# Placement of the delta-net convolutions in the vector engine's sliding-window attention loop

A Trainium2 kernel in raw Bass, reviewed for correctness before it was run.

## The reference

~~~python
import numpy as np
import jax
import jax.numpy as jnp
from jax import lax
D_MODEL = 1024
BATCH = 1
SEQ = 512
DEPTH = 2
SWA_Q_HEADS = 8
SWA_KV_HEADS = 2
SWA_HEAD_DIM = 64
WINDOW = 128
ROT_DIM = SWA_HEAD_DIM // 4
ROPE_THETA = 500000.0
GDN_HEADS = 4
GDN_HEAD_DIM = 128
CONV_K = 4
GDN_CHUNK = 64
RET_HEADS = 4
RET_QK_DIM = 256
RET_V_DIM = 512
RET_CHUNK = 128
XPOS_THETA = 10000.0
N_GROUPS = 4
EXPERTS_PER_GROUP = 8
N_EXPERTS = N_GROUPS * EXPERTS_PER_GROUP
TOP_K = 2
D_EXPERT = 512
MOE_BLOCK = 128
EPS = 1e-6
SWA_Q_W = SWA_Q_HEADS * SWA_HEAD_DIM
SWA_KV_W = SWA_KV_HEADS * SWA_HEAD_DIM
GDN_W = GDN_HEADS * GDN_HEAD_DIM
EVEN_SPLITS = (SWA_Q_W, SWA_KV_W, SWA_KV_W, 3 * GDN_W, GDN_W, GDN_HEADS, GDN_HEADS)
EVEN_IN = SWA_Q_W + 2 * SWA_KV_W + 4 * GDN_W + 2 * GDN_HEADS
EVEN_MIX = SWA_Q_W + GDN_W
RET_QK_W = RET_HEADS * RET_QK_DIM
RET_V_W = RET_HEADS * RET_V_DIM
ODD_SPLITS = (RET_QK_W, RET_QK_W, RET_V_W, RET_V_W)
ODD_IN = 2 * RET_QK_W + 2 * RET_V_W
ODD_MIX = RET_V_W
kernel_name = 'hybrid_swa_gdn_retention_hmoe'
def _split(t, sizes):
    cuts = np.cumsum(np.asarray(sizes))[:-1].tolist()
    return jnp.split(t, cuts, axis=-1)
def rms_norm(x, gain=None):
    xf = x.astype(jnp.float32)
    y = xf * lax.rsqrt(jnp.mean(jnp.square(xf), axis=-1, keepdims=True) + EPS)
    if gain is not None:
        y = y * gain.astype(jnp.float32)
    return y.astype(x.dtype)
def l2_norm(x):
    xf = x.astype(jnp.float32)
    return xf * lax.rsqrt(jnp.sum(xf * xf, axis=-1, keepdims=True) + EPS)
def partial_rope(x, pos):
    half = ROT_DIM // 2
    inv_freq = 1.0 / (ROPE_THETA ** (jnp.arange(half, dtype=jnp.float32) * 2.0 / ROT_DIM))
    ang = pos[:, None] * inv_freq[None, :]
    cos = jnp.cos(ang)[None, :, None, :].astype(x.dtype)
    sin = jnp.sin(ang)[None, :, None, :].astype(x.dtype)
    x1 = x[..., :half]
    x2 = x[..., half:ROT_DIM]
    return jnp.concatenate([x1 * cos - x2 * sin, x2 * cos + x1 * sin, x[..., ROT_DIM:]], axis=-1)
def xpos_rotate(x, pos):
    half = x.shape[-1] // 2
    freq = 1.0 / (XPOS_THETA ** jnp.linspace(0.0, 1.0, half, dtype=jnp.float32))
    ang = pos[:, None] * freq[None, :]
    cos = jnp.cos(ang)[None, :, None, :].astype(x.dtype)
    sin = jnp.sin(ang)[None, :, None, :].astype(x.dtype)
    x1 = x[..., 0::2]
    x2 = x[..., 1::2]
    return jnp.stack([x1 * cos - x2 * sin, x2 * cos + x1 * sin], axis=-1).reshape(x.shape)
def causal_depthwise_conv(x, w):
    k_len, ch = w.shape
    return lax.conv_general_dilated(x, w[:, None, :], window_strides=(1,), padding=[(k_len - 1, 0)],
                                    dimension_numbers=('NWC', 'WIO', 'NWC'), feature_group_count=ch)
def sliding_window_attention(q, k, v, sinks):
    bsz, s, hq, dh = q.shape
    hkv = k.shape[2]
    grp = hq // hkv
    n = s // WINDOW
    qb = q.reshape(bsz, n, WINDOW, hkv, grp, dh)
    def band(t):
        t = t.reshape(bsz, n, WINDOW, hkv, dh)
        prev = jnp.pad(t, ((0, 0), (1, 0), (0, 0), (0, 0), (0, 0)))[:, :-1]
        return jnp.concatenate([prev, t], axis=2)
    kb, vb = band(k), band(v)
    scores = jnp.einsum('bnqhgd,bnkhd->bhgnqk', qb, kb).astype(jnp.float32) * (dh ** -0.5)
    blk = jnp.arange(n)[:, None] * WINDOW
    qpos = blk + jnp.arange(WINDOW)[None, :]
    kpos = blk - WINDOW + jnp.arange(2 * WINDOW)[None, :]
    rel = qpos[:, :, None] - kpos[:, None, :]
    mask = (rel >= 0) & (rel < WINDOW) & (kpos[:, None, :] >= 0)
    scores = jnp.where(mask, scores, -jnp.inf)
    sink = jnp.broadcast_to(sinks.astype(jnp.float32).reshape(1, hkv, grp, 1, 1, 1), scores.shape[:-1] + (1,))
    probs = jax.nn.softmax(jnp.concatenate([scores, sink], axis=-1), axis=-1)[..., :-1]
    out = jnp.einsum('bhgnqk,bnkhd->bnqhgd', probs.astype(v.dtype), vb)
    return out.reshape(bsz, s, hq * dh)
def gated_delta_rule(q, k, v, beta, g):
    bsz, s, h, dk = q.shape
    dv = v.shape[-1]
    c = GDN_CHUNK
    n = s // c
    def to_chunks(t):
        t = t.reshape((bsz, n, c, h) + t.shape[3:])
        return jnp.moveaxis(t, 3, 1)
    q, k, v, beta, g = map(to_chunks, (q, k, v, beta, g))
    g = jnp.cumsum(g, axis=-1)
    incl = jnp.tril(jnp.ones((c, c), dtype=bool))
    strict = jnp.tril(jnp.ones((c, c), dtype=bool), -1)
    decay = jnp.exp(jnp.where(incl, g[..., :, None] - g[..., None, :], -jnp.inf))
    kb = k * beta[..., None]
    lower = jnp.where(strict, jnp.einsum('bhnid,bhnjd->bhnij', kb, k) * decay, 0.0)
    eye = jnp.eye(c, dtype=jnp.float32)
    t_inv = lax.linalg.triangular_solve(eye + lower, jnp.broadcast_to(eye, lower.shape),
                                        left_side=True, lower=True)
    u = t_inv @ (v * beta[..., None])
    w = t_inv @ (kb * jnp.exp(g)[..., None])
    intra = jnp.einsum('bhnid,bhnjd->bhnij', q, k) * decay
    q_dec = q * jnp.exp(g)[..., None]
    g_last = g[..., -1]
    k_dec = k * jnp.exp(g_last[..., None] - g)[..., None]
    xs = tuple(jnp.moveaxis(t, 2, 0) for t in (u, w, intra, q_dec, k_dec, jnp.exp(g_last)))
    def step(state, inp):
        u_c, w_c, a_c, qd_c, kd_c, gl_c = inp
        v_new = u_c - jnp.einsum('bhck,bhkv->bhcv', w_c, state)
        out = jnp.einsum('bhck,bhkv->bhcv', qd_c, state) + jnp.einsum('bhij,bhjv->bhiv', a_c, v_new)
        state = state * gl_c[..., None, None] + jnp.einsum('bhck,bhcv->bhkv', kd_c, v_new)
        return state, out
    state0 = jnp.zeros((bsz, h, dk, dv), jnp.float32)
    _, out = lax.scan(step, state0, xs)
    return jnp.transpose(out, (1, 0, 3, 2, 4)).reshape(bsz, s, h, dv)
def multiscale_retention(q, k, v):
    bsz, s, h, dk = q.shape
    dv = v.shape[-1]
    c = RET_CHUNK
    n = s // c
    log_gamma = jnp.log(1.0 - 2.0 ** (-5.0 - jnp.arange(h, dtype=jnp.float32)))
    idx = jnp.arange(c, dtype=jnp.float32)
    rel = idx[:, None] - idx[None, :]
    decay = jnp.exp(jnp.where(rel >= 0, rel * log_gamma[:, None, None], -jnp.inf))
    xi = jnp.exp((idx + 1.0) * log_gamma[:, None])[..., None]
    zeta = jnp.exp((c - 1.0 - idx) * log_gamma[:, None])[..., None]
    gamma_c = jnp.exp(c * log_gamma)[:, None, None]
    def to_chunks(t):
        return jnp.transpose(t.reshape(bsz, n, c, h, t.shape[-1]), (1, 0, 3, 2, 4))
    def step(state, inp):
        q_c, k_c, v_c = inp
        inner = jnp.einsum('bhik,bhjk->bhij', q_c, k_c) * decay
        out = jnp.einsum('bhij,bhjv->bhiv', inner, v_c) + jnp.einsum('bhik,bhkv->bhiv', q_c, state) * xi
        state = state * gamma_c + jnp.einsum('bhjk,bhjv->bhkv', k_c * zeta, v_c)
        return state, out
    state0 = jnp.zeros((bsz, h, dk, dv), jnp.float32)
    _, out = lax.scan(step, state0, (to_chunks(q), to_chunks(k), to_chunks(v)))
    return jnp.transpose(out, (1, 0, 3, 2, 4)).reshape(bsz, s, h, dv)
def attn_delta_mixer(h, pos, w_in, conv_w, a_log, dt_bias, q_gain, k_gain, sinks, gdn_gain, w_out):
    bsz, s, _ = h.shape
    aq, ak, av, bqkv, bz, ba, bb = _split(h @ w_in, EVEN_SPLITS)
    q = rms_norm(aq.reshape(bsz, s, SWA_Q_HEADS, SWA_HEAD_DIM), q_gain)
    k = rms_norm(ak.reshape(bsz, s, SWA_KV_HEADS, SWA_HEAD_DIM), k_gain)
    v = av.reshape(bsz, s, SWA_KV_HEADS, SWA_HEAD_DIM)
    y_a = sliding_window_attention(partial_rope(q, pos), partial_rope(k, pos), v, sinks)
    qkv = jax.nn.silu(causal_depthwise_conv(bqkv, conv_w))
    bq, bk, bv = jnp.split(qkv, 3, axis=-1)
    head_shape = (bsz, s, GDN_HEADS, GDN_HEAD_DIM)
    bq = l2_norm(bq.reshape(head_shape)) * (GDN_HEAD_DIM ** -0.5)
    bk = l2_norm(bk.reshape(head_shape))
    bv = bv.reshape(head_shape).astype(jnp.float32)
    beta = jax.nn.sigmoid(bb.astype(jnp.float32))
    g = -jnp.exp(a_log.astype(jnp.float32)) * jax.nn.softplus(ba.astype(jnp.float32) + dt_bias.astype(jnp.float32))
    o = gated_delta_rule(bq, bk, bv, beta, g)
    o = rms_norm(o, gdn_gain).astype(h.dtype) * jax.nn.silu(bz.reshape(head_shape))
    y_b = o.reshape(bsz, s, GDN_W)
    return jnp.concatenate([y_a, y_b], axis=-1) @ w_out
def retention_mixer(h, pos, w_in, w_out):
    bsz, s, _ = h.shape
    q, k, v, z = _split(h @ w_in, ODD_SPLITS)
    qk_shape = (bsz, s, RET_HEADS, RET_QK_DIM)
    q = xpos_rotate(q.reshape(qk_shape), pos).astype(jnp.float32)
    k = xpos_rotate(k.reshape(qk_shape), pos).astype(jnp.float32) * (RET_QK_DIM ** -0.5)
    v = v.reshape(bsz, s, RET_HEADS, RET_V_DIM).astype(jnp.float32)
    o = rms_norm(multiscale_retention(q, k, v)).astype(h.dtype).reshape(bsz, s, ODD_MIX)
    return (jax.nn.silu(z) * o) @ w_out
def hierarchical_moe(x, w_rg, b_rg, w_re, b_re, w_gate, w_up, w_down):
    bsz, s, d = x.shape
    xt = x.reshape(-1, d)
    n_tok = xt.shape[0]
    n_assign = n_tok * TOP_K
    grp_prob = jax.nn.softmax((xt @ w_rg).astype(jnp.float32) + b_rg.astype(jnp.float32), axis=-1)
    grp_p, grp_idx = lax.top_k(grp_prob, 1)
    exp_logits = ((xt @ w_re).astype(jnp.float32) + b_re.astype(jnp.float32)).reshape(n_tok, N_GROUPS, EXPERTS_PER_GROUP)
    exp_logits = exp_logits[jnp.arange(n_tok), grp_idx[:, 0]]
    exp_p, exp_idx = lax.top_k(jax.nn.softmax(exp_logits, axis=-1), TOP_K)
    gates = grp_p * exp_p / jnp.sum(exp_p, axis=-1, keepdims=True)
    expert_id = (grp_idx * EXPERTS_PER_GROUP + exp_idx).reshape(-1)
    token_id = jnp.repeat(jnp.arange(n_tok), TOP_K)
    order = jnp.argsort(expert_id)
    e_sorted = expert_id[order]
    tok_sorted = token_id[order]
    gate_sorted = gates.reshape(-1)[order]
    counts = jnp.bincount(expert_id, length=N_EXPERTS)
    start = jnp.cumsum(counts) - counts
    padded = (counts + MOE_BLOCK - 1) // MOE_BLOCK * MOE_BLOCK
    padded_end = jnp.cumsum(padded)
    dest = padded_end[e_sorted] - padded[e_sorted] + jnp.arange(n_assign) - start[e_sorted]
    n_rows = n_assign + N_EXPERTS * MOE_BLOCK
    n_blocks = n_rows // MOE_BLOCK
    x_rows = jnp.zeros((n_rows, d), x.dtype).at[dest].set(xt[tok_sorted])
    block_expert = jnp.minimum(jnp.searchsorted(padded_end, jnp.arange(n_blocks) * MOE_BLOCK, side='right'), N_EXPERTS - 1)
    def expert_block(args):
        xb, e = args
        hid = jax.nn.silu(xb @ w_gate[e]) * (xb @ w_up[e])
        return hid @ w_down[e]
    y_rows = lax.map(expert_block, (x_rows.reshape(n_blocks, MOE_BLOCK, d), block_expert)).reshape(n_rows, d)
    y = jnp.zeros((n_tok, d), x.dtype).at[tok_sorted].add(y_rows[dest] * gate_sorted[:, None].astype(x.dtype))
    return y.reshape(bsz, s, d)
def setup_inputs(seed: int = 0) -> dict:
    key = jax.random.key(seed)
    ks = jax.random.split(key, 24)
    f32 = jnp.float32
    n_even = (DEPTH + 1) // 2
    n_odd = DEPTH // 2
    def normal(k, shape, scale):
        return jax.random.normal(k, shape, f32) * scale
    def gain(k, shape):
        return 1.0 + 0.02 * jax.random.normal(k, shape, f32)
    dt = jnp.exp(jax.random.uniform(ks[5], (n_even, GDN_HEADS), f32, np.log(1e-3), np.log(1e-1)))
    return {
        'x': normal(ks[0], (BATCH, SEQ, D_MODEL), 1.0),
        'ln_mix_even': gain(ks[1], (n_even, D_MODEL)),
        'w_in_even': normal(ks[2], (n_even, D_MODEL, EVEN_IN), D_MODEL ** -0.5),
        'conv_w_even': normal(ks[3], (n_even, CONV_K, 3 * GDN_W), CONV_K ** -0.5),
        'a_log_even': jnp.log(jax.random.uniform(ks[4], (n_even, GDN_HEADS), f32, 1.0, 16.0)),
        'dt_bias_even': dt + jnp.log(-jnp.expm1(-dt)),
        'q_gain_even': gain(ks[6], (n_even, SWA_HEAD_DIM)),
        'k_gain_even': gain(ks[7], (n_even, SWA_HEAD_DIM)),
        'sinks_even': normal(ks[8], (n_even, SWA_Q_HEADS), 1.0),
        'gdn_gain_even': gain(ks[9], (n_even, GDN_HEAD_DIM)),
        'w_out_even': normal(ks[10], (n_even, EVEN_MIX, D_MODEL), EVEN_MIX ** -0.5),
        'ln_mix_odd': gain(ks[11], (n_odd, D_MODEL)),
        'w_in_odd': normal(ks[12], (n_odd, D_MODEL, ODD_IN), D_MODEL ** -0.5),
        'w_out_odd': normal(ks[13], (n_odd, ODD_MIX, D_MODEL), ODD_MIX ** -0.5),
        'ln_ffn': gain(ks[14], (DEPTH, D_MODEL)),
        'w_router_group': normal(ks[15], (DEPTH, D_MODEL, N_GROUPS), D_MODEL ** -0.5),
        'b_router_group': normal(ks[16], (DEPTH, N_GROUPS), 0.01),
        'w_router_expert': normal(ks[17], (DEPTH, D_MODEL, N_EXPERTS), D_MODEL ** -0.5),
        'b_router_expert': normal(ks[18], (DEPTH, N_EXPERTS), 0.01),
        'w_gate': normal(ks[19], (DEPTH, N_EXPERTS, D_MODEL, D_EXPERT), D_MODEL ** -0.5),
        'w_up': normal(ks[20], (DEPTH, N_EXPERTS, D_MODEL, D_EXPERT), D_MODEL ** -0.5),
        'w_down': normal(ks[21], (DEPTH, N_EXPERTS, D_EXPERT, D_MODEL), D_EXPERT ** -0.5),
    }
def reference(x, ln_mix_even, w_in_even, conv_w_even, a_log_even, dt_bias_even, q_gain_even, k_gain_even,
              sinks_even, gdn_gain_even, w_out_even, ln_mix_odd, w_in_odd, w_out_odd, ln_ffn,
              w_router_group, b_router_group, w_router_expert, b_router_expert, w_gate, w_up, w_down):
    pos = jnp.arange(x.shape[1], dtype=jnp.float32)
    for layer in range(DEPTH):
        i = layer // 2
        if layer % 2 == 0:
            x = x + attn_delta_mixer(rms_norm(x, ln_mix_even[i]), pos, w_in_even[i], conv_w_even[i],
                                     a_log_even[i], dt_bias_even[i], q_gain_even[i], k_gain_even[i],
                                     sinks_even[i], gdn_gain_even[i], w_out_even[i])
        else:
            x = x + retention_mixer(rms_norm(x, ln_mix_odd[i]), pos, w_in_odd[i], w_out_odd[i])
        x = x + hierarchical_moe(rms_norm(x, ln_ffn[layer]), w_router_group[layer], b_router_group[layer],
                                 w_router_expert[layer], b_router_expert[layer], w_gate[layer],
                                 w_up[layer], w_down[layer])
    return x
_drawn_inputs = setup_inputs
def setup_inputs(seed=0):
    import zlib
    import numpy as np
    out = dict(_drawn_inputs(seed))
    spreads = {}
    factors = {'k_gain_even': 2.751}
    for name, (base, spread) in spreads.items():
        noise = np.random.default_rng([zlib.crc32(name.encode()), seed]).standard_normal(out[name].shape)
        drawn = base * np.exp(spread * noise) if base else spread * noise
        out[name] = jnp.asarray(drawn.astype(out[name].dtype))
    for name, factor in factors.items():
        out[name] = (out[name] * factor).astype(out[name].dtype)
    return out
~~~

## The kernel before

This version passed the check below.

Parts that the change does not touch are left out, as marked.

~~~python
from contextlib import ExitStack
import numpy as np
import concourse.bass as bass
from concourse import mybir
F32 = mybir.dt.float32
F32R = mybir.dt.float32r
I32 = mybir.dt.int32
ALU = mybir.AluOpType
ACT = mybir.ActivationFunctionType
AX = mybir.AxisListType.X
P = 128
D = 1024
SEQ = 512
NT = SEQ // P
KT = D // P
EPS = 1e-6
BIG = 1e30
RING = 6
SLOT = 4096
AH, AKV, ADH = 8, 2, 64
AQK = AH + AKV
GH, GD, CONV, CH = 4, 128, 4, 64
LEVELS = 6
RH, RQ, RV = 4, 256, 512
NG, EPG, NE, DE = 4, 8, 32, 512
SLOTS = 64
NR = NG + NE
# ... lines 28 to 70 left out
def program(nc, x, ln_mix_even, w_in_even, conv_w_even, a_log_even, dt_bias_even, q_gain_even, k_gain_even,
# ... lines 72 to 79 left out
    with ctx:
        def sb(name, shape, dt=F32):
            return ctx.enter_context(nc.sbuf_tensor(name, shape, dt))
        def sem(name):
            return ctx.enter_context(nc.semaphore(name))
# ... lines 85 to 89 left out
        X = sb("X", [P, NT, D])
        XN, XN_r = sb_twin("XN", [P, NT, D])
        HT, HT_r = sb_twin("HT", [P, KT, SEQ])
        CE = sb("CE", [P, n_even])
# ... lines 94 to 97 left out
        WR = sb("WR", [P, KT, NR])
        br = sb("br", [P, NR])
        SCR_N = 12600
        CO_AT = SCR_N - n_odd
        SCR, SCR_r = sb_twin("SCR", [P, SCR_N])
        PARAMS = 16 * 7
        PB = [ctx.enter_context(nc.psum_tensor(f"bank{i}", [P, 512], F32)) for i in range(8)]
# ... lines 105 to 108 left out
        HTU = ring_r[:, 1, :].rearrange("p (k n) -> p k n", k=KT)
        HTU0 = ring_r[:, 4, :].rearrange("p (k n) -> p k n", k=KT)
        WU0 = ring_r[:, 5, :]
        WU = [ring_r[:, 5, :], ring_r[:, 0, :]]
# ... lines 113 to 163 left out
        RAW = RING // 2
# ... lines 165 to 183 left out
        S = {}
# ... lines 185 to 202 left out
        TR_OUT = (0, 8, 12, 20, 24)
# ... lines 204 to 296 left out
        SC = s_(AH * 256).rearrange("p (h n) -> p h n", h=AH)
        PT = s_(AH * 256).rearrange("p (h n) -> p h n", h=AH)
# ... lines 299 to 303 left out
        G_STAGES = dict(g_by_dve=("g_pre", "g_one", "g_gates", "g_left"), g_by_act=("g_exp", "g_ln"))
# ... lines 305 to 307 left out
        WUQ = ring_r[:, 3, :]
        E_GDN, E_OUT = 5, 5 + 4 * GH
# ... lines 310 to 330 left out
                act.wait_ge(sg("a_proj"), 4)
            else:
                act.wait_ge(*((sg("d_z"), h) if i == 3 else (sg("d_proj"), 3 * (h - 1) + i + 1)))
            act.copy(gdn_part(WU0, n), gdn_part(slot_of(c), n)).then_inc(sg("e_upper"), 1)
        def split_gdn_pool(pool, n):
            c = gdn_at[n // 4]
            pool.wait_ge(sg("e_upper"), E_GDN + n + 1)
            pool.tensor_tensor(gdn_part(ring_r[:, c % RING, :], n), gdn_part(slot_of(c), n), gdn_part(WU0, n).bitcast(F32), ALU.subtract).then_inc(sg("e_lower"), 1)
        def oute_part(i):
            return c_oute + i // 4, slice(i % 4 * SLOT // 4, (i % 4 + 1) * SLOT // 4)
        def split_oute_act(act, i):
            c, a = oute_part(i)
            act.wait_ge(sg("d_z"), GH)
            act.wait_ge(w_landed[c % RING], landed(c))
            act.copy(ring_r[:, 4 + i // 4, a], slot_of(c)[:, a]).then_inc(sg("e_upper"), 1)
        def split_oute_pool(pool):
            for i in range(8):
                c, a = oute_part(i)
                pool.wait_ge(sg("e_upper"), E_OUT + i + 1)
                pool.tensor_tensor(ring_r[:, c % RING, a], slot_of(c)[:, a], ring_r[:, 4 + i // 4, a].bitcast(F32), ALU.subtract).then_inc(sg("e_lower"), 1)
        def attn_pe(pe):
            for n in range(8):
                c, t = (c_kv, n) if n < 4 else (c_q, n - 4)
                if n >= 4:
                    pe.wait_ge(sg("a_proj_out"), n - 3)
                width = 264 if n < 4 else 512
                w = [a[:, 0:KT * width].rearrange("p (k n) -> p k n", k=KT) for a in (WU0 if n < 4 else WUQ, ring_r[:, c, :])]
                for k in range(KT):
                    if n % 4 == 0 and k % 2 == 0:
                        pe.wait_ge(sg("e_lower"), 1 if n == 0 else 2 + k // 2)
                    mm = split_mm(pe, PB[4 + n % 4][:, 0:width], [a[:, k, t * P:(t + 1) * P] for a in (HTU0, HT_r)], [a[:, k, :] for a in w], k == 0, k == KT - 1)
                mm.then_inc(sg("a_proj"), 1)
            pe.wait_ge(*g_stage("g_gates"))
            pe.wait_ge(params_in, PARAMS)
            pe.transpose(PB[2][:, 0:48], cwr[0:48, :], ident[0:48, 0:48]).then_inc(sg("d_cw"), 1)
            pe.matmul(PB[0][:, 0:16], const("cum"), g_val, start=True, stop=True)
            pe.matmul(PB[1][:, 0:16], const("chunk"), g_val, start=True, stop=True).then_inc(sg("g_cum"), 1)
            pe.wait_ge(sg("a_proj_out"), 8)
            for n in range(5):
                gproj_pe(pe, n)
            pe.wait_ge(sg("a_rope"), 1)
            pe.wait_ge(sg("d_conv_ready"), 1)
            for t in range(NT):
                b = PB[2 + t % 2]
                if t >= 2:
                    pe.wait_ge(sg("a_qt_out"), t - 1)
                for j in range(4):
                    pe.transpose(b[:, j * P:(j + 1) * P], QKv[:, t, j * P:(j + 1) * P], ident)
                pe.transpose(PB[6][:, t * P:(t + 1) * P], QKv[:, t, 512:640], ident).then_inc(sg("a_qt"), 1)
            for t in range(NT):
                if t == 0:
                    pe.wait_ge(sg("a_qt_out"), NT + 1)
                    pe.wait_ge(*g_stage("g_left"))
                lo = max(t - 1, 0) * P
                n = (t + 1) * P - lo
                if t:
                    pe.wait_ge(sg("a_masked"), 4 * t)
                for g in range(2):
                    for j in range(4):
                        h = 4 * g + j
                        mm = pe.matmul(PB[h // 2][:, (h % 2) * 256 + 256 - n:(h % 2) * 256 + 256], qT[64 * g:64 * g + 64, j, t * P:(t + 1) * P],
                                       kT[64 * g:64 * g + 64, lo:lo + n], start=True, stop=True)
                        if h % 2:
                            mm.then_inc(sg("a_scores"), 1)
                gproj_pe(pe, 5 + 3 * t)
                gproj_pe(pe, 6 + 3 * t)
                pe.wait_ge(sg("a_exp"), AH * (t + 1))
                for hp in range(4):
                    if hp == 1 or t + hp == 0:
                        g_left_bank(pe, 6 + 3 * t if hp else 2)
                    if hp >= 2:
                        pe.wait_ge(sg("a_pt_out"), 4 * t + hp - 1)
                    for h in (2 * hp, 2 * hp + 1):
                        for b in range(0 if t else 1, 2):
                            mm = pe.transpose(PB[4 + hp % 2][:, (h % 2) * 256 + b * P:(h % 2) * 256 + (b + 1) * P], SC[:, h, b * P:(b + 1) * P], ident)
                    mm.then_inc(sg("a_pt"), 1)
                for h in range(AH):
                    pe.wait_ge(sg("a_pt_out"), 4 * t + h // 2 + 1)
                    if t and h == 0:
                        pe.wait_ge(sg("a_y"), t)
                    for b in range(0 if t else 1, 2):
                        mm = pe.matmul(PB[6][:, h * 64:(h + 1) * 64], PT[:, h, b * P:(b + 1) * P],
                                       A1[:, t - 1 + b, 640 + 64 * (h // 4):704 + 64 * (h // 4)], start=(b == (0 if t else 1)), stop=(b == 1))
                mm.then_inc(sg("a_pv"), 1)
                gproj_pe(pe, 7 + 3 * t)
        def attn_act(act, step):
            for n in range(8):
                t = n % 4
                act.wait_ge(sg("a_proj"), n + 1)
                if n < 4:
                    act.copy(A1[:, t, 512:776], PB[4 + n % 4][:, 0:264]).then_inc(sg("a_proj_out"), 1)
                else:
                    act.copy(A1[:, t, 0:512].rearrange("p (j g d) -> p g j d", j=4, g=2),
                             PB[4 + n % 4][:, :].rearrange("p (g j d) -> p g j d", g=2, j=4)).then_inc(sg("a_proj_out"), 1)
                if n == 3:
                    for i in range(4):
                        split_gdn_act(act, i)
                    act.wait_ge(params_in, PARAMS)
                    act.wait_ge(*g_stage("g_pre"))
                    act.activation(g_e, g_abs, ACT.Exp, scale=-1.0)
                    act.activation(ea[:, 0:4], alog_b, ACT.Exp)
                    act.activation(beta.rearrange("p (t h) -> p t h", t=NT), A1[:, :, 772:776], ACT.Exp, scale=-1.0).then_inc(sg("g_by_act"), 1)
                    act.wait_ge(*g_stage("g_one"))
                    act.activation(g_sp, g_e, ACT.Ln).then_inc(sg("g_by_act"), 1)
            act.wait_ge(sg("a_proj_out"), 8)
            act.activation(sq_tmp, QKv, ACT.Square).then_inc(sg("a_sq"), 1)
            for n in range(5):
                gproj_act(act, n)
            for t in range(NT):
                act.wait_ge(sg("a_qt"), t + 1)
                act.copy(qT[:, :, t * P:(t + 1) * P], PB[2 + t % 2][:, :].rearrange("p (j q) -> p j q", j=4)).then_inc(sg("a_qt_out"), 1)
            act.copy(kT, PB[6][:, :]).then_inc(sg("a_qt_out"), 1)
            for n in range(3):
                gsilu_act(act, n)
            for t in range(NT):
                act.wait_ge(sg("a_max"), t + 1)
                w = slice(0, 256) if t else slice(P, 256)
                for h in range(AH):
                    act.activation(SC[:, h, w], SC[:, h, w], ACT.Exp, bias=a_nmax[:, h:h + 1], accum_out=a_sum[:, h:h + 1]).then_inc(sg("a_exp"), 1)
                act.activation(a_sink, a_sink, ACT.Exp).then_inc(sg("a_sinkexp"), 1)
                gsilu_act(act, 4 + 3 * t)
                gproj_act(act, 5 + 3 * t)
                gproj_act(act, 6 + 3 * t)
                gsilu_act(act, 5 + 3 * t)
                for hp in range(4):
                    act.wait_ge(sg("a_pt"), 4 * t + hp + 1)
                    o = PT[:, 2 * hp:2 * hp + 2, w]
                    act.copy(o, PB[4 + hp % 2][:, :].rearrange("p (h n) -> p h n", h=2)[:, :, w]).then_inc(sg("a_pt_out"), 1)
                gsilu_act(act, 6 + 3 * t)
                gproj_act(act, 7 + 3 * t)
        def attn_pool(pool, step):
            pool.wait_ge(sg("a_sums"), 1)
            step.then(pool.tensor_scalar(a_rs, a_ss, 1.0 / ADH, EPS, ALU.mult, ALU.add))
            pool.tensor_tensor(a_rs, a_rs, mhalf[:, 0:40], ALU.pow).then_inc(sg("a_rstd"), 1)
        def attn_dve(dve, step):
            dve.wait_ge(params_in, PARAMS)
            dve.wait_ge(sg("a_proj_out"), 4)
            gv = lambda a: a.rearrange("p (t h) -> p t h", t=NT)
            bh = lambda a: a[:, None, :].to_broadcast([P, NT, 4])
            step.then(dve.tensor_tensor(gv(g_raw), A1[:, :, 768:772], bh(dtb_b), ALU.add))
            step.then(dve.tensor_scalar(g_val, g_raw, -1.0, None, ALU.mult))
            dve.tensor_tensor(g_abs, g_val, g_raw, ALU.max).then_inc(sg("g_by_dve"), 1)
            step.then(dve.tensor_scalar(g_raw, g_raw, 0.0, None, ALU.max))
            dve.wait_ge(*g_stage("g_exp"))
            dve.tensor_scalar(g_e, g_e, 1.0, None, ALU.add).then_inc(sg("g_by_dve"), 1)
            step.then(dve.tensor_scalar(beta, beta, 1.0, None, ALU.add))
            step.then(dve.reciprocal(beta, beta))
            dve.wait_ge(*g_stage("g_ln"))
            step.then(dve.tensor_tensor(g_raw, g_raw, g_sp, ALU.add))
            dve.scalar_tensor_tensor(gv(g_val), gv(g_raw), -1.0, bh(ea[:, 0:4]), ALU.mult, ALU.mult).then_inc(sg("g_by_dve"), 1)
            dve.wait_ge(sg("d_cw"), 1)
            dve.tensor_copy(cw, PB[2][:, 0:48]).then_inc(sg("d_conv_ready"), 1)
            dve.wait_ge(sg("d_conv_ready"), 1)
            dve.wait_ge(sg("a_proj"), 8)
            dve.memset(xc[:, :, 0:3], 0.0).then_inc(sg("d_conv_ready"), 1)
            dve.wait_ge(sg("a_sq"), 1)
            dve.tensor_reduce(a_ss.rearrange("p (t h) -> p t h", t=NT), sq_tmp.rearrange("p t (h d) -> p t h d", d=ADH), AX, ALU.add).then_inc(sg("a_sums"), 1)
            dve.wait_ge(sg("a_rstd"), 1)
            dve.wait_ge(sg("a_proj_out"), 8)
            for t in range(NT):
                v = QKv[:, t, :].rearrange("p (h d) -> p h d", d=ADH)
                step(dve.tensor_tensor(v, v, a_rs[:, t * 10:(t + 1) * 10, None].to_broadcast([P, AQK, ADH]), ALU.mult))
            step.wait()
            step.then(dve.tensor_tensor(QKv, QKv, qk_gain[:, None, :].to_broadcast([P, NT, 640]), ALU.mult))
            x1 = [QKv[:, t, :].rearrange("p (h d) -> p h d", d=ADH)[:, :, 0:8] for t in range(NT)]
            x2 = [QKv[:, t, :].rearrange("p (h d) -> p h d", d=ADH)[:, :, 8:16] for t in range(NT)]
            rot = [[rt[:, a, t * 80:(t + 1) * 80].rearrange("p (h d) -> p h d", d=8) for t in range(NT)] for a in range(4)]
            for t in range(NT):
                cs = const("rcos")[:, None, t * 8:(t + 1) * 8].to_broadcast([P, AQK, 8])
                sn = const("rsin")[:, None, t * 8:(t + 1) * 8].to_broadcast([P, AQK, 8])
                step(dve.tensor_tensor(rot[0][t], x1[t], cs, ALU.mult))
                step(dve.tensor_tensor(rot[1][t], x2[t], sn, ALU.mult))
                step(dve.tensor_tensor(rot[2][t], x2[t], cs, ALU.mult))
                step(dve.tensor_tensor(rot[3][t], x1[t], sn, ALU.mult))
            step.wait()
            for t in range(NT):
                step(dve.tensor_tensor(x1[t], rot[0][t], rot[1][t], ALU.subtract))
                step(dve.tensor_tensor(x2[t], rot[2][t], rot[3][t], ALU.add))
            step.wait()
            dve.tensor_copy(rt[:, 0, 0:1], rt[:, 0, 0:1]).then_inc(sg("a_rope"), 1)
            dve.wait_ge(sg("g_cum"), 1)
            step(dve.tensor_copy(G_col, PB[0][:, 0:16]))
            step(dve.tensor_copy(GL_col, PB[1][:, 0:16]))
            step.wait()
            dve.tensor_tensor(GL_col, GL_col, G_col, ALU.subtract).then_inc(sg("g_by_dve"), 1)
            for n in range(3):
                gconv_dve(dve, n, step)
            for t in range(NT):
                w = slice(0, 256) if t else slice(P, 256)
                n = 256 if t else P
                for b in range(4):
                    dve.wait_ge(sg("a_scores"), 4 * t + b + 1)
                    dve.scalar_tensor_tensor(SC[:, 2 * b:2 * b + 2, w], PB[b][:, :].rearrange("p (h n) -> p h n", h=2)[:, :, w], ADH ** -0.5,
                                             const("window")[:, None, w].to_broadcast([P, 2, n]), ALU.mult, ALU.add).then_inc(sg("a_masked"), 1)
                dve.wait_ge(sg("a_masked"), 4 * (t + 1))
                step.then(dve.tensor_reduce(a_max, SC[:, :, w], AX, ALU.max))
                step.then(dve.tensor_tensor(a_max, a_max, sink_b, ALU.max))
                step(dve.tensor_tensor(a_sink, sink_b, a_max, ALU.subtract))
                step.wait()
                dve.tensor_scalar(a_nmax, a_max, -1.0, None, ALU.mult).then_inc(sg("a_max"), 1)
                for n in range(3):
                    gconv_dve(dve, 4 + 3 * t + n, step)
                dve.wait_ge(sg("a_exp"), AH * (t + 1))
                dve.wait_ge(sg("a_sinkexp"), t + 1)
                step.then(dve.tensor_tensor(a_rec, a_sum, a_sink, ALU.add))
                step.then(dve.reciprocal(a_rec, a_rec))
                dve.wait_ge(sg("a_pv"), t + 1)
                dve.tensor_tensor(XN[:, t, 0:512].rearrange("p (h d) -> p h d", h=AH), PB[6][:, :].rearrange("p (h d) -> p h d", h=AH),
                                  a_rec[:, :, None].to_broadcast([P, AH, ADH]), ALU.mult).then_inc(sg("a_y"), 1)
        t4 = lambda a: a.rearrange("p (t n) -> p t n", t=NT)
        r_ = Carve(ring[:, 0:2, :].rearrange("p a n -> p (a n)"), 2 * SLOT)
        CV = [r_(3 * 512).rearrange("p (s n) -> p s n", s=3) for _ in range(GH)]
        xc = r_(3 * 515).rearrange("p (s n) -> p s n", s=3)
        zs_at = lambda h: XN[:, :, 512 + h * GD:512 + (h + 1) * GD]
        def g_bank(n):
            return PB[(7, 5, 4, 7, 5)[n] if n < 5 else (7, 5, 7)[(n - 5) % 3]]
        def g_left_bank(eng, n):
            eng.wait_ge(*((sg("d_zs"), n // 4 + 1) if n % 4 == 3 else (sg("d_x"), 3 * (n // 4) + n % 4 + 1)))
        def gproj_pe(pe, n):
            if n >= 4 * GH:
                return
            h, s = n // 4, n % 4
            w = [a.rearrange("p (k s n) -> p k s n", k=KT, s=4)[:, :, s, :] for a in (WU0, ring_r[:, gdn_at[h] % RING, :])]
            pe.wait_ge(sg("e_lower"), E_GDN + n + 1)
            if n >= 3:
                g_left_bank(pe, max(m for m in range(n) if g_bank(m) is g_bank(n)))
            for k in range(KT):
                mm = split_mm(pe, g_bank(n)[:, :], [a[:, k, :] for a in w], (HTU0[:, k, :], HT_r[:, k, :]), k == 0, k == KT - 1)
            mm.then_inc(sg("d_z" if s == 3 else "d_proj"), 1)
        def gproj_act(act, n):
            if n >= 4 * GH:
                return
            h, s = n // 4, n % 4
            if s < 3:
                act.wait_ge(sg("d_proj"), 3 * h + s + 1)
                if n == 0:
                    act.wait_ge(sg("d_conv_ready"), 2)
                if h:
                    act.wait_ge(sg("d_conv"), 3 * (h - 1) + s + 1)
                act.copy(xc[:, s, 3:515], g_bank(n)[:, :]).then_inc(sg("d_x"), 1)
            else:
                act.wait_ge(sg("d_z"), h + 1)
                act.activation(zs_at(h), t4(g_bank(n)[:, :]), ACT.Silu).then_inc(sg("d_zs"), 1)
            split_gdn_act(act, n + 4)
        def gsilu_act(act, n):
            if n >= 4 * GH:
                return
            h, s = n // 4, n % 4
            if s < 3:
                act.wait_ge(sg("d_conv"), 3 * h + s + 1)
                act.activation(CV[h][:, s, :], CV[h][:, s, :], ACT.Silu).then_inc(sg("d_silu"), 1)
        def gconv_dve(dve, n, step):
            h, s = n // 4, n % 4
            if s == 3 or n >= 4 * GH:
                return
            o = CV[h][:, s, :]
            dve.wait_ge(sg("d_x"), 3 * h + s + 1)
            tap = lambda i: cw[:, i * 12 + 4 * s + h:i * 12 + 4 * s + h + 1]
            step.then(dve.tensor_scalar(o, xc[:, s, 0:512], tap(0), None, ALU.mult))
            for i in (1, 2):
                step.then(dve.scalar_tensor_tensor(o, xc[:, s, i:i + 512], tap(i), o, ALU.mult, ALU.add))
            dve.scalar_tensor_tensor(o, xc[:, s, 3:515], tap(3), o, ALU.mult, ALU.add).then_inc(sg("d_conv"), 1)
        s_.n = mixed
        hb_ = Carve(HT[:, :, :].rearrange("p k n -> p (k n)"), KT * SEQ)
        heads = []
        for u in range(2):
            def b512(u=u):
                return t4((hb_ if u and hb_.n + 512 <= hb_.size else s_)(512))
            w = dict(N1=b512(), nwT=b512(), e_dec=b512(), e_decT=b512(), eGB=b512(), Tm=b512(), TTm=b512(), Cm=b512(),
                     qd=b512(), kbg=b512(), kd=b512(), vb=b512(), og=b512(), VN=s_(128), St=s_(128),
                     n_ss=small(16), n_rs=small(16), o_ss=small(4), o_rs=small(4), bank=[PB[4 * u + i] for i in range(4)])
            heads.append(type("Head", (), w))
        pairs = [(2 * g, 2 * g + 1) for g in range(GH // 2)]
        def gb_bank(h):
            return heads[h % 2].bank[h // 2]
        def nth(h, n=0, of=1):
            return 2 * of * (h // 2) + 2 * n + h % 2 + 1
        def set_free(eng, h):
            if h < 2:
                eng.wait_ge(sg("a_y"), NT)
                eng.wait_ge(sg("d_z"), GH)
            else:
                eng.wait_ge(sg("d_v"), nth(h - 2, 2 * NT - 1, 2 * NT))
                eng.wait_ge(sg("d_o"), nth(h - 2, 2 * NT - 1, 2 * NT))
                eng.wait_ge(sg("d_oss"), nth(h - 2))
        def squares_at(h):
            H = heads[h % 2]
            return (H.N1, H.nwT) if h < 2 else (H.og, H.kd)
        def norm_col(h, s, t):
            return 8 * (h // 2) + 4 * s + t
        def gdn_norms_pe(pe):
            for h in range(GH):
                pe.wait_ge(sg("d_sq"), h + 1)
                for s in range(2):
                    for t in range(NT):
                        c = norm_col(h, s, t)
                        mm = pe.matmul(heads[h % 2].bank[1][:, c:c + 1], squares_at(h)[s][:, t, :], ones[:, 0:1], start=True, stop=True)
                mm.then_inc(sg("d_ss"), 1)
        def gdn_pe(pe):
            def pair_steps(pair):
                for n in range(2 * NT):
                    t, half = n // 2, (n % 2) * CH
                    r, m = slice(half, half + CH), n % 2
                    for h in pair:
                        H = heads[h % 2]
                        pe.matmul(H.bank[3 * m][r, 0:GD], H.TTm[:, t, r], H.vb[:, t, :], start=True, stop=False)
                        pe.wait_ge(sg("d_S"), nth(h, n, 2 * NT + 1))
                        pe.matmul(H.bank[3 * m][r, 0:GD], H.nwT[:, t, r], H.St, start=False, stop=True).then_inc(sg("d_v"), 1)
                        if n >= 2:
                            pe.wait_ge(sg("d_o_out"), nth(h, n - 2, 2 * NT))
                        pe.matmul(H.bank[1][r, m * GD:(m + 1) * GD], H.qd[:, t, r], H.St, start=True, stop=False)
                    for h in pair:
                        H = heads[h % 2]
                        pe.wait_ge(sg("d_v_out"), nth(h, n, 2 * NT))
                        pe.matmul(H.bank[2][:, 0:GD], H.kd[r, t, :], H.VN[r, :], start=True, stop=True).then_inc(sg("d_kv_new"), 1)
                        pe.matmul(H.bank[1][r, m * GD:(m + 1) * GD], H.e_decT[r, t, r], H.VN[r, :], start=False, stop=True).then_inc(sg("d_o"), 1)
            for pair in pairs:
                for h in pair:
                    if h == 0:
                        pe.wait_ge(sg("a_masked"), 4 * NT)
                    elif h == 1:
                        pe.wait_ge(sg("a_pt_out"), 4 * NT)
                        pe.wait_ge(sg("a_y"), NT)
                        g_left_bank(pe, 4 * GH - 1)
                    else:
                        pe.wait_ge(sg("d_v_out"), nth(h - 2, 2 * NT - 1, 2 * NT))
                        pe.wait_ge(sg("d_o_out"), nth(h - 2, 2 * NT - 1, 2 * NT))
                        pe.wait_ge(sg("d_S"), nth(h - 2, 2 * NT, 2 * NT + 1))
                    for t in range(NT):
                        mm = pe.matmul(gb_bank(h)[:, t * P:(t + 1) * P], g_val[:, 4 * t + h:4 * t + h + 1].to_broadcast([P, P]), const("cum"), start=True, stop=True)
                    mm.then_inc(sg("d_gb"), 1)
                if pair[0] == 0:
                    gdn_norms_pe(pe)
                for h in pair:
                    H = heads[h % 2]
                    pe.wait_ge(sg("d_rs"), h % 2 + 1)
                    for s in range(2):
                        for t in range(NT):
                            mm = pe.matmul(H.bank[2 + s][:, t * P:(t + 1) * P], H.n_rs[:, norm_col(h, s, t):norm_col(h, s, t) + 1].to_broadcast([P, P]), ident, start=True, stop=True)
                    mm.then_inc(sg("d_rb"), 1)
                for h in pair:
                    H, cv = heads[h % 2], CV[h]
                    pe.wait_ge(sg("d_qk"), nth(h))
                    pe.wait_ge(sg("d_egb"), nth(h))
                    if h >= 2:
                        pe.wait_ge(sg("d_y"), h - 1)
                    pe.wait_ge(sg("d_ss_out"), h % 2 + 1)
                    for t in range(NT):
                        mm = pe.matmul(H.bank[t // 2][:, (t % 2) * 256:(t % 2) * 256 + 256], cv[:, 1, t * P:(t + 1) * P], cv[:, 0:2, t * P:(t + 1) * P],
                                       start=True, stop=True)
                    mm.then_inc(sg("d_kk"), 1)
                    for s in range(2):
                        for t in range(NT):
                            mm = pe.transpose(H.bank[2 + s][:, t * P:(t + 1) * P], cv[:, 1 + s, t * P:(t + 1) * P], ident)
                    mm.then_inc(sg("d_kv"), 1)
                for lv in range(LEVELS):
                    for h in pair:
                        H = heads[h % 2]
                        pe.wait_ge(sg("d_T"), nth(h, lv, LEVELS))
                        for t in range(NT):
                            mm = pe.matmul(H.bank[0][:, t * P:(t + 1) * P], H.Cm[:, t, :], H.TTm[:, t, :] if lv else ident, start=True, stop=True)
                        mm.then_inc(sg("d_n1"), 1)
                    for h in pair if lv else ():
                        H = heads[h % 2]
                        pe.wait_ge(sg("d_n1_out"), nth(h, lv - 1, LEVELS - 1))
                        pe.wait_ge(sg("d_Tm"), nth(h, lv - 1, LEVELS - 1))
                        for t in range(NT):
                            mm = pe.matmul(H.bank[1][:, t * P:(t + 1) * P], H.Tm[:, t, :], H.N1[:, t, :], start=True, stop=True)
                        mm.then_inc(sg("d_tt"), 1)
                        if lv < LEVELS - 1:
                            if lv == 1:
                                pe.wait_ge(sg("d_scaled"), nth(h))
                            for t in range(NT):
                                mm = pe.matmul(H.bank[2][:, t * P:(t + 1) * P], H.N1[:, t, :], H.Tm[:, t, :], start=True, stop=True)
                            mm.then_inc(sg("d_t"), 1)
                for h in pair:
                    H = heads[h % 2]
                    pe.wait_ge(sg("d_inv"), nth(h))
                    for t in range(NT):
                        mm = pe.matmul(H.bank[3][:, t * P:(t + 1) * P], H.kbg[:, t, :], H.TTm[:, t, :], start=True, stop=True)
                    mm.then_inc(sg("d_w"), 1)
                for h in pair:
                    pe.wait_ge(sg("d_w_out"), nth(h))
                    pe.wait_ge(sg("d_qd"), nth(h))
                pair_steps(pair)
                for h in pair:
                    pe.wait_ge(sg("d_v_out"), nth(h, 2 * NT - 1, 2 * NT))
                    pe.wait_ge(sg("d_zs"), h + 1)
                    for t in range(NT):
                        mm = pe.transpose(heads[h % 2].bank[0][:, t * P:(t + 1) * P], zs_at(h)[:, t, :], ident)
                    mm.then_inc(sg("d_zt"), 1)
        def gdn_act(act, step):
            act.wait_ge(*g_stage("g_left"))
            act.activation(kd_scale, GL_col, ACT.Exp).then_inc(sg("d_eg"), 1)
            act.activation(eG, G_col, ACT.Exp).then_inc(sg("d_eg"), 1)
            act.wait_ge(sg("d_eg"), 2)
            for h in range(GH):
                act.wait_ge(sg("d_silu"), 3 * h + 3)
                set_free(act, h % 2)
                for s in range(2):
                    ins = act.activation(squares_at(h)[s], t4(CV[h][:, s, :]), ACT.Square)
                    if s == 0:
                        step.then(ins)
                ins.then_inc(sg("d_sq"), 1)
            for pair in pairs:
                for h in pair:
                    H = heads[h % 2]
                    act.wait_ge(sg("d_diff"), nth(h))
                    act.activation(H.eGB, t4(gb_bank(h)[:, :]), ACT.Exp).then_inc(sg("d_egb"), 1)
                    step(act.activation(H.e_dec, H.e_dec, ACT.Exp))
                    step.wait()
                    act.activation(H.e_decT, H.e_decT, ACT.Exp, scale=-1.0).then_inc(sg("d_dec"), 1)
                for h in pair:
                    H = heads[h % 2]
# ... lines 745 to 756 left out
                for lv in range(1, LEVELS):
                    for h in pair:
                        H = heads[h % 2]
# ... lines 760 to 763 left out
                for h in pair:
                    H = heads[h % 2]
                    act.wait_ge(sg("d_w"), nth(h))
                    act.activation(H.nwT, t4(H.bank[3][:, :]), ACT.Copy, scale=-1.0).then_inc(sg("d_w_out"), 1)
                for n in range(2 * NT):
                    t, half = n // 2, (n % 2) * CH
                    r, m = slice(half, half + CH), n % 2
                    for h in pair:
                        H = heads[h % 2]
                        act.wait_ge(sg("d_v"), nth(h, n, 2 * NT))
                        act.copy(H.VN[r, :], H.bank[3 * m][r, 0:GD]).then_inc(sg("d_v_out"), 1)
                    for h in pair:
                        H = heads[h % 2]
                        act.wait_ge(sg("d_o"), nth(h, n, 2 * NT))
                        act.copy(H.og[r, t, :], H.bank[1][r, m * GD:(m + 1) * GD]).then_inc(sg("d_o_out"), 1)
                for h in pair:
                    H = heads[h % 2]
# ... lines 781 to 787 left out
        def gdn_pool(pool, step):
# ... lines 789 to 794 left out
            for pair in pairs:
                if pair[0]:
                    split_oute_pool(pool)
                for h in pair:
                    H = heads[h % 2]
# ... lines 800 to 802 left out
        def gdn_dve(dve, step):
# ... lines 804 to 810 left out
            for pair in pairs:
                if pair[0]:
                    unit(pair)
                for h in pair:
                    H = heads[h % 2]
# ... lines 816 to 828 left out
                for h in pair:
                    H = heads[h % 2]
# ... lines 831 to 834 left out
                for h in pair:
                    H = heads[h % 2]
# ... lines 837 to 844 left out
                for h in pair:
                    H = heads[h % 2]
                    dve.wait_ge(sg("d_T"), nth(h, 0, LEVELS))
                    dve.tensor_tensor(H.Tm, bc("ident"), H.Cm, ALU.subtract).then_inc(sg("d_Tm"), 1)
                for h in pair:
                    H = heads[h % 2]
                    dve.wait_ge(sg("d_egb"), nth(h))
                    dve.tensor_tensor(H.qd, t4(CV[h][:, 0, :]), H.eGB, ALU.mult).then_inc(sg("d_qd"), 1)
                for lv in range(LEVELS):
                    for h in pair:
                        H = heads[h % 2]
# ... lines 856 to 860 left out
                    for h in pair:
                        H = heads[h % 2]
# ... lines 863 to 868 left out
                    for h in pair if 0 < lv < LEVELS - 1 else ():
                        H = heads[h % 2]
# ... lines 871 to 875 left out
                for n in range(2 * NT):
                    t, half = n // 2, (n % 2) * CH
                    for h in pair:
                        H = heads[h % 2]
# ... lines 880 to 882 left out
                for h in pair:
                    H = heads[h % 2]
# ... lines 885 to 890 left out
        YTU = SCR_r[:, mixed:mixed + 2 * 2048].rearrange("p (k n) -> p k n", k=KT)
# ... lines 892 to 934 left out
        PAIRS = NE // 2
        s_.n, s_.size = 0, CO_AT
        tg = lambda a: a.rearrange("p (t n) -> p t n", t=NT)
        OH = [tg(r32(s_(NT * P))) for _ in range(2)]
        XG, XTt = s_(D), s_(D).rearrange("p (k n) -> p k n", k=KT)
        SIL, HHT = s_(512), s_(4 * SLOTS)
        YU, YL = r32(s_(D)), r32(s_(D))
        OT = r32(s_(512))
        GSL = s_(2)
        XNU = HT_r[:, :, :].rearrange("p k n -> p (k n)").rearrange("p (t n) -> p t n", t=NT)
        LT = XG[:, 0:512]
        LG = tg(s_(NT * NR))
# ... lines 947 to 952 left out
        MM = tg(MMz[:, 0:NT * NE])
        cnt_f = s_(1)
        cnt = sb("cnt", [P, 1], I32)
        PER_LAYER = dict(logits=1, logitsT=1, logitsT_out=1, masks=1, counts=1, gdiff=1, ediff=1, rexp=2, routed=1, xn_upper=NT, xn_lower=NT,
# ... lines 957 to 961 left out
        OVER = dict(pe=("v_gat", "v_xt", "v_g0", "v_u0", "v_ht0", "v_y0", "v_g1", "v_u1", "v_ht1", "v_y1", "v_comb"),
# ... lines 963 to 1064 left out
        BX, BXT, BGU, BH, BY, BC = PB[0:2], (PB[2], PB[0]), PB[3], PB[4], PB[5], PB[6:8]
# ... lines 1066 to 1434 left out
        KZ = s_(3 * 256).rearrange("p (t m n) -> p t m n", t=3, m=2)
# ... lines 1436 to 1439 left out
        VO = XN[:, 0:2, :].rearrange("p a (b n) -> p (a b) n", b=2)
        ZS = XN[:, 2:4, :].rearrange("p a (b n) -> p (a b) n", b=2)
# ... lines 1442 to 1668 left out
        R_END = (0, R_EVEN, R_MOE0, R_ODD, R_MOE1)[upto]
# ... lines 1670 to 1798 left out
_INS = ['x', 'ln_mix_even', 'w_in_even', 'conv_w_even', 'a_log_even', 'dt_bias_even', 'q_gain_even', 'k_gain_even',
# ... lines 1800 to 1803 left out
def kernel(**inputs):
# ... lines 1805 to 1809 left out
    for name, a in [(n, inputs[n]) for n in _INS] + [("const_even", packed(tab_even)), ("const_odd", packed(tab_odd))]:
        a = np.ascontiguousarray(a)
        arrays[f"in_{name}_dram"] = a
        args.append(nc.dram_tensor(f"in_{name}_dram", a.shape, mybir.dt.from_np(a.dtype), kind="ExternalInput").ap())
    args.append(nc.dram_tensor("out_0_dram", (1, SEQ, D), F32, kind="ExternalOutput").ap())
# ... lines 1815 to 1818 left out
~~~

## The change

In each attention tile, the vector engine interleaves three `gconv_dve` calls, for short depthwise convolutions of the gated delta-net path, with the softmax bookkeeping. The new version keeps one call between the row maximum and the denominator, where the engine would otherwise idle while ScalarE exponentiates. It moves the other two behind the final scaling of the attention output. The reciprocal and the `a_y` release are meant to come sooner, with the remaining convolutions filling the gap before the next tile's scores arrive.

~~~diff
--- before.py
+++ after.py
@@ -527,17 +527,19 @@
                 step.then(dve.tensor_tensor(a_max, a_max, sink_b, ALU.max))
                 step(dve.tensor_tensor(a_sink, sink_b, a_max, ALU.subtract))
                 step.wait()
                 dve.tensor_scalar(a_nmax, a_max, -1.0, None, ALU.mult).then_inc(sg("a_max"), 1)
-                for n in range(3):
+                for n in range(1):
                     gconv_dve(dve, 4 + 3 * t + n, step)
                 dve.wait_ge(sg("a_exp"), AH * (t + 1))
                 dve.wait_ge(sg("a_sinkexp"), t + 1)
                 step.then(dve.tensor_tensor(a_rec, a_sum, a_sink, ALU.add))
                 step.then(dve.reciprocal(a_rec, a_rec))
                 dve.wait_ge(sg("a_pv"), t + 1)
                 dve.tensor_tensor(XN[:, t, 0:512].rearrange("p (h d) -> p h d", h=AH), PB[6][:, :].rearrange("p (h d) -> p h d", h=AH),
                                   a_rec[:, :, None].to_broadcast([P, AH, ADH]), ALU.mult).then_inc(sg("a_y"), 1)
+                for n in range(1, 3):
+                    gconv_dve(dve, 4 + 3 * t + n, step)
         t4 = lambda a: a.rearrange("p (t n) -> p t n", t=NT)
         r_ = Carve(ring[:, 0:2, :].rearrange("p a n -> p (a n)"), 2 * SLOT)
         CV = [r_(3 * 512).rearrange("p (s n) -> p s n", s=3) for _ in range(GH)]
         xc = r_(3 * 515).rearrange("p (s n) -> p s n", s=3)
~~~

## The check

The check is the build for the chip, then a run in the instruction-level simulator with its race detector on. The run must end, and the outputs must be finite and agree with the reference within bounds. The ways it can end:

A. it passes
B. a data race: two accesses to the same memory (SBUF, PSUM or DRAM) that nothing orders, a PSUM bank conflict among them
C. a semaphore race: a wait that different increments can meet, or an increment or clear that is not ordered with a wait and can change what the wait sees
D. deadlock or hang: instructions wait on each other for ever, whether the build finds the cycle, the simulator stops, or the run times out
E. NaN or inf turns up in an output or on the way
F. wrong values: finite, but they differ from the reference by more than the check allows
G. a read of memory that was never written or still holds another tile's data, or an access out of bounds
H. the build refuses the kernel: no space, an operand or instruction that the hardware rules do not allow, or a check of the builder such as low-precision accumulation
I. the chip stops the program with an error

## The review, before the run

The change adds no operand, shape or buffer. It only reorders one in-order stream, DVE's, so the main risk is how that stream meets the ACT and PE streams.

**Convolution numbering.** `gconv_dve(n)` has h = n // 4 and s = n % 4, does nothing for s == 3, and otherwise ends in `.then_inc(sg("d_conv"), 1)`. The calls still run in the order 0,1,2,4,5,6,…, so the total stays 12. Each `d_conv` value still means the same convolution.

**DVE at t = 0.** Convolutions 0, 1 and 2 run before the loop (`d_conv` = 3). After `a_max` comes `gconv_dve(4)` (`d_conv` = 4). DVE then waits for `a_exp` ≥ 8, `a_sinkexp` ≥ 1 and `dve.wait_ge(sg("a_pv"), t + 1)`. Convolutions 5 and 6 now come after that wait.

**ACT at t = 0.**
- The eight exponentials and `a_sinkexp` complete.
- `gsilu_act(4)` needs `d_conv` ≥ 4, which is met.
- `gproj_act(5)` and `gproj_act(6)` need `d_conv` ≥ 2 and ≥ 3, both met, plus `d_proj` 5 and 6, which PE issues before its `a_exp` wait.
- `gsilu_act(act, 5 + 3 * t)` has n = 5, h = 1, s = 1, so it executes `act.wait_ge(sg("d_conv"), 3 * h + s + 1)`, that is ≥ 5.
- Only after that wait does ACT reach the `for hp in range(4)` loop, which copies `PT` and increments `a_pt_out`.

**PE at t = 0.**
- After `a_exp` ≥ 8 it transposes hp = 0 and hp = 1. The `g_left_bank` wait at hp = 1 is on `d_x` ≥ 6, which `gproj_act(6)` supplies.
- At hp = 2 it executes `pe.wait_ge(sg("a_pt_out"), 4 * t + hp - 1)`, that is ≥ 1.
- The `PT` matmuls also wait on `a_pt_out`, and `a_pv` is incremented only after the last of them.

**The cycle.** ACT waits for the fifth `d_conv`. DVE will issue it only after `a_pv` ≥ 1. PE raises `a_pv` only after `a_pt_out`, and ACT raises `a_pt_out` only after the wait it is stuck in. `d_conv` stands at 4 and `a_pt_out` at 0. In the shown code `gconv_dve` is the only incrementer of `d_conv`, so no other engine breaks the ring. In the old order DVE ran 5 and 6 before blocking on `a_pv`, and ACT's wait was met.

**Later trips.**
- t = 1: `gsilu_act(8)` wants 7. DVE would have 6, because n = 7 has s = 3 and adds nothing. It would block too.
- t = 2: `gsilu_act(11)` has s = 3 and does not wait, so that trip would be safe.
- t = 3: `gsilu_act(14)` wants 12 against 11. It would block again.

The old ACT order was written for three `gconv_dve` calls ahead of `a_pv`; only `gsilu_act(6 + 3 * t)` sits after the `PT` copies. Moving convolution 6 alone would have been compatible. Moving convolution 5 is not.

**Checked and found safe.**
- `xc[:, s]` reuse: `gproj_act` still waits for the previous head's `d_conv` before overwriting, and `gconv_dve` still waits for `d_x`.
- `CV[h]` slices: each still has DVE as its writer, then ACT's in-place Silu after `d_conv`.
- `a_max`, `a_nmax`, `a_sink`, `a_sum`: the next trip's rewrite still follows this trip's reads, and the `step` waits are kept.
- PSUM banks: the moved code touches none, and `PB[6]` is still released by `a_y`.
- Numerics: the arithmetic is the same and no dtype changed.
- Before t = 0 reaches the ring, the instruction order matches the passing version, so a race reported earlier is unlikely.

The place that deserves the least trust is the pair of moved calls against `gsilu_act(act, 5 + 3 * t)` on ACT. With strict FIFO engine streams the run stops in the first attention tile of the even layer.

Chances: A 2%, B 1%, C 1%, D 95%, E 0%, F 0.5%, G 0.3%, H 0.1%, I 0.1%.

Forecast: D.

## The result

The version deadlocked.

~~~text
DeadlockException: Deadlock detected!
simulate(): machine quiescent with 71 timeline(s) still parked — deadlock:
  core 0 I-2368: parked on SemWait { wait: SyncWait { sync_type: semaphore, id: 221, ant_name: Some("a_pv"), wait_mode: sem_ge_imm, wait_value: Some(1), wait_reg: None }, receive_overhead_ns: 7 }
  core 0 I-2370: parked on DeviceAcquire { device: Engine { engine: DVE, component: WAIT_STAGE }, role: OTHER, parts: DeviceParts { mask: 65535, mode: 0 } }
  core 0 I-2372: parked on DeviceAcquire { device: Engine { engine: DVE, component: WAIT_STAGE }, role: OTHER, parts: DeviceParts { mask: 65535, mode: 0 } }
  core 0 I-2374: parked on DeviceAcquire { device: Engine { engine: DVE, component: WAIT_STAGE }, role: OTHER, parts: DeviceParts { mask: 65535, mode: 0 } }
  core 0 I-2376: parked on DeviceAcquire { device: Engine { engine: DVE, component: WAIT_STAGE }, role: OTHER, parts: DeviceParts { mask: 65535, mode: 0 } }
  core 0 I-2378: parked on DeviceAcquire { device: Engine { engine: DVE, component: WAIT_STAGE }, role: OTHER, parts: DeviceParts { mask: 65535, mode: 0 } }
  core 0 I-2380: parked on DeviceAcquire { device: Engine { engine: DVE, component: WAIT_STAGE }, role: OTHER, parts: DeviceParts { mask: 65535, mode: 0 } }
  core 0 I-2382: parked on DeviceAcquire { device: Engine { engine: DVE, component: WAIT_STAGE }, role: OTHER, parts: DeviceParts { mask: 65535, mode: 0 } }
  core 0 I-2384: parked on DeviceAcquire { device: Engine { engine: DVE, component: WAIT_STAGE }, role: OTHER, parts: DeviceParts { mask: 65535, mode: 0 } }
  core 0 I-2392: parked on DeviceAcquire { device: Engine { engine: DVE, component: ISSUE_QUEUE }, role: OTHER, parts: DeviceParts { mask: 65535, mode: 0 } }
  core 0 I-450: parked on SemWait { wait: SyncWait { sync_type: semaphore, id: 141, ant_name: Some("e_upper"), wait_mode: sem_ge_imm, wait_value: Some(17), wait_reg: None }, receive_overhead_ns: 35 }
  core 0 I-452: parked on DeviceAcquire { device: Engine { engine: Pool, component: WAIT_STAGE }, role: OTHER, parts: DeviceParts { mask: 65535, mode: 0 } }
  core 0 I-454: parked on DeviceAcquire { device: Engine { engine: Pool, component: WAIT_STAGE }, role: OTHER, parts: DeviceParts { mask: 65535, mode: 0 } }
  core 0 I-456: parked on DeviceAcquire { device: Engine { engine: Pool, component: WAIT_STAGE }, role: OTHER, parts: DeviceParts { mask: 65535, mode: 0 } }
  core 0 I-458: parked on DeviceAcquire { device: Engine { engine: Pool, component: WAIT_STAGE }, role: OTHER, parts: DeviceParts { mas
~~~

## The repair

A later version passed the same check. Against the failing version:

~~~diff
--- before.py
+++ after.py
@@ -442,26 +442,26 @@
             act.copy(kT, PB[6][:, :]).then_inc(sg("a_qt_out"), 1)
             for n in range(3):
                 gsilu_act(act, n)
             for t in range(NT):
                 act.wait_ge(sg("a_max"), t + 1)
                 w = slice(0, 256) if t else slice(P, 256)
                 for h in range(AH):
                     act.activation(SC[:, h, w], SC[:, h, w], ACT.Exp, bias=a_nmax[:, h:h + 1], accum_out=a_sum[:, h:h + 1]).then_inc(sg("a_exp"), 1)
                 act.activation(a_sink, a_sink, ACT.Exp).then_inc(sg("a_sinkexp"), 1)
-                gsilu_act(act, 4 + 3 * t)
                 gproj_act(act, 5 + 3 * t)
                 gproj_act(act, 6 + 3 * t)
-                gsilu_act(act, 5 + 3 * t)
                 for hp in range(4):
                     act.wait_ge(sg("a_pt"), 4 * t + hp + 1)
                     o = PT[:, 2 * hp:2 * hp + 2, w]
                     act.copy(o, PB[4 + hp % 2][:, :].rearrange("p (h n) -> p h n", h=2)[:, :, w]).then_inc(sg("a_pt_out"), 1)
+                gsilu_act(act, 4 + 3 * t)
+                gsilu_act(act, 5 + 3 * t)
                 gsilu_act(act, 6 + 3 * t)
                 gproj_act(act, 7 + 3 * t)
         def attn_pool(pool, step):
             pool.wait_ge(sg("a_sums"), 1)
             step.then(pool.tensor_scalar(a_rs, a_ss, 1.0 / ADH, EPS, ALU.mult, ALU.add))
             pool.tensor_tensor(a_rs, a_rs, mhalf[:, 0:40], ALU.pow).then_inc(sg("a_rstd"), 1)
         def attn_dve(dve, step):
             dve.wait_ge(params_in, PARAMS)
             dve.wait_ge(sg("a_proj_out"), 4)
~~~

## Which parts matter

Each of these was run through the same check:

- only the part of the repair at lines 451 to 454 (from `gsilu_act(act, 4 + 3 * t)`) of the failing version: deadlocked, as before
- only the part of the repair at lines 459 to 459 (from `gsilu_act(act, 6 + 3 * t)`) of the failing version: deadlocked, as before

## Why

The fault is a ring of three in-order streams in trip t = 0 of the attention loop. The change moved `gconv_dve` calls 5 and 6 behind `dve.wait_ge(sg("a_pv"), t + 1)`, while ACT still waited for call 5 before the copies that lead to `a_pv`.

Code order in trip t = 0:
- **DVE:** calls 0, 1 and 2 before the loop bring `d_conv` to 3. Call 4 brings it to 4. Then comes the wait for `a_pv` ≥ 1, and only later call 5, which would give the fifth increment.
- **ACT:** the exponentials, `gsilu_act(act, 4 + 3 * t)` (needs 4, met), `gproj_act` 5 and 6, then `gsilu_act(act, 5 + 3 * t)`. That last call has h = 1, s = 1 and waits for `d_conv` ≥ 5. The `PT` copies that increment `a_pt_out` come after it.
- **PE:** transposes for hp = 0 and 1, then `pe.wait_ge(sg("a_pt_out"), 4 * t + hp - 1)` at hp = 2, which needs 1. The `PT` matmuls whose last one increments `a_pv` come after it.

DVE therefore waits for PE, PE for ACT, and ACT for DVE. In the old order all three calls of the trip stood before the `a_pv` wait, so ACT's wait was met.

The message fits. I-2368 waits for `a_pv` with value 1, and t + 1 = 1 only at t = 0. The DVE entries behind it are held at the wait stage and the issue queue.

Pool waits for `e_upper` ≥ 17. In `split_gdn_pool` that is 5 + n + 1 with n = 11. Part 11 is copied by `split_gdn_act(act, n + 4)` inside `gproj_act(7)`, at the end of trip 0. Pool's wait is thus a consequence, and it places ACT short of that copy in `gproj_act(7)`. The printed message breaks off before any ACT or PE entry, so their places come from the code.

The repair puts `gsilu_act` 4 + 3t and 5 + 3t after the `PT` copies. ACT then produces `a_pt_out` without needing a convolution that DVE holds behind `a_pv`. PE raises `a_pv`, DVE runs the moved calls, and ACT's later waits are met. This removes the ring itself, so it is a cure.

Neither half works alone:
- **Lines 451 to 454 only:** this deletes both calls and does not put them back. The first ring goes, but `d_silu` gets 3 increments before the loop and 3 from `gsilu_act(6 + 3t)` (n = 6, 9, 12). `gdn_act` waits for `3 * h + 3`, which is 9 at h = 2. On the shown code that wait is never met, so this is probably a different deadlock. Its message is not printed.
- **Line 459 only:** this adds second copies of the calls, but the blocking call before the copies remains, so the ring is unchanged.

By count, the move of `gsilu_act(4 + 3t)` is not needed. It waits for 4, nothing, 9 and 11 in the four trips, and DVE has reached 4, 6, 9 and 11 before its `a_pv` wait. `gsilu_act(5 + 3t)` waits for 5, 7, nothing and 12, so it would also block at t = 1 and t = 3. Moving that call alone past the copies should be enough (not run).

## On a chip

It would hang on a chip as well. The Trainium skill's PSUM page says the ScalarE and VectorE queues are strict FIFO and that matmuls start and complete in program order, so no engine could step past its blocked wait. No chip run is shown.

## The review in hindsight

The review was right. The deciding step was to place ACT's `gsilu_act(act, 5 + 3 * t)` before the `PT` copies, compute its wait as `d_conv` ≥ 5, and set that against the 4 DVE has reached when it blocks on `a_pv`. It then followed `a_pt_out` through PE to close the ring. The reported wait on `a_pv` with value 1 is the DVE side of that ring, in the trip the review named. Its counts for the later trips (6 against 7, none, 11 against 12) also hold.

One claim was given without its count: that moving convolution 6 alone would have been compatible. The arithmetic supports it. With two calls left ahead of `a_pv`, `d_conv` would stand at 5, 7, 9 and 12 there, which meets every `gsilu_act` wait that precedes the copies. That variant is not run.

## What to carry to other kernels

When work is moved later past a wait in one in-order stream, list every wait in the other streams on the semaphores that work increments. Check that none of them that needs the moved work stands, directly or through other semaphores and streams, ahead of the increment that the crossed wait needs. Count this for every trip, because calls that do nothing in some trips can make one trip safe and the next one block. A partner stream reordered to match must keep every call: here neither deleting the early calls nor adding later ones was enough alone.
